# A change to a kernel

A Trainium2 kernel in Tile. Each change is traced through the code before it is run; then its result is given, and at the end why.

## The inputs

From the reference program:

~~~python
D_MODEL = 1024
BATCH = 1
SEQ = 128
DEPTH = 2
DEC_BATCH = 1
DEC_SEQ = 512
PAST_LEN = 128
GRID_W = 64
N_BRANCH = 4
BR_WIDTH = 512
EPS = 1e-6
Q_BLOCK = 128
CONV_K = 4
RW_HEADS = 8
RW_HEAD = 64
RW_DECAY_LORA = 64
RW_A_LORA = 64
RW_GN_EPS = 64e-5
RW_PRE = 3 * BR_WIDTH + RW_DECAY_LORA + RW_A_LORA
MLA_HEADS = 8
MLA_NOPE = 64
MLA_ROPE = 32
MLA_QK = MLA_NOPE + MLA_ROPE
MLA_V = 64
MLA_Q_RANK = 384
MLA_KV_RANK = 256
ROPE_THETA = 10000.0
SSD_HEADS = 8
SSD_HEAD_DIM = 64
SSD_GROUPS = 2
SSD_HPG = SSD_HEADS // SSD_GROUPS
SSD_STATE = 64
SSD_CHUNK = 128
SSD_CONV_DIM = BR_WIDTH + 2 * SSD_GROUPS * SSD_STATE
LRU_WIDTH = 512
LRU_BLOCKS = 8
LRU_BLOCK = LRU_WIDTH // LRU_BLOCKS
LRU_C = 8.0
IN_WIDTHS = (RW_PRE, BR_WIDTH, MLA_Q_RANK, MLA_KV_RANK + MLA_ROPE, BR_WIDTH, BR_WIDTH, SSD_CONV_DIM, 2 * SSD_HEADS, LRU_WIDTH, LRU_WIDTH, N_BRANCH * D_MODEL)
F32 = jnp.float32
kernel_name = 'hybrid_rwkv_mla_ssd_lru_diffusion_step'
~~~

The reference program's inputs, by name, type and shape:

~~~text
x_prompt: float32 [1, 128, 1024]
x_sample: float32 [1, 512, 1024]
cache_mla_ckv: float32 [1, 2, 128, 256]
cache_mla_krope: float32 [1, 2, 128, 32]
state_rwkv: float32 [1, 2, 2, 8, 64, 64]
state_ssd: float32 [1, 2, 2, 8, 64, 64]
state_lru: float32 [1, 2, 2, 512]
c: float32 [1, 1024]
c_ctx: float32 [1024]
ada_w: float32 [2, 1024, 3072]
ada_b: float32 [2, 3072]
norm_g: float32 [2, 1024]
w_in: float32 [2, 1024, 9776]
rw_mu: float32 [2, 1664]
rw_w0: float32 [2, 2, 512]
rw_w2: float32 [2, 2, 64, 512]
rw_a0: float32 [2, 2, 512]
rw_a2: float32 [2, 2, 64, 512]
rw_kk: float32 [2, 512]
rw_ka: float32 [2, 512]
rw_rk: float32 [2, 8, 64]
rw_ln_g: float32 [2, 512]
rw_ln_b: float32 [2, 512]
mla_qa_g: float32 [2, 384]
mla_q_up: float32 [2, 384, 768]
mla_kva_g: float32 [2, 256]
mla_kv_up: float32 [2, 256, 1024]
mla_qn_g: float32 [2, 96]
mla_kn_g: float32 [2, 96]
ssd_conv_w: float32 [2, 4, 768]
ssd_conv_b: float32 [2, 768]
ssd_dt_bias: float32 [2, 2, 8]
ssd_a_log: float32 [2, 2, 8]
ssd_d: float32 [2, 8]
ssd_norm_g: float32 [2, 512]
lru_conv_w: float32 [2, 4, 512]
lru_conv_b: float32 [2, 512]
lru_wa: float32 [2, 2, 8, 64, 64]
lru_ba: float32 [2, 2, 512]
lru_wx: float32 [2, 2, 8, 64, 64]
lru_bx: float32 [2, 2, 512]
lru_lambda: float32 [2, 2, 512]
w_branch: float32 [2, 4, 512, 1024]
w_out: float32 [2, 1024, 1024]
~~~

## The kernel

This version passes the check below. Parts that the changes do not touch are left out, as marked.

~~~python
import math
from contextlib import ExitStack
from itertools import chain
import numpy as np
import concourse.bass as bass
import concourse.tile as tile
from concourse import mybir
from concourse._compat import with_exitstack
F32 = mybir.dt.float32
F32R = mybir.dt.float32r
I32 = mybir.dt.int32
AF = mybir.ActivationFunctionType
ALU = mybir.AluOpType
AX = mybir.AxisListType
PSUM = bass.MemoryType.PSUM
DRAM = bass.MemoryType.DRAM
L = 2
D = 1024
TL, TC = 512, 128
T = TL + TC
PARTS = ((0, 384), (384, T))
C1 = math.exp(-0.5)
EPS = 1e-6
Z_RW, Z_RWG, Z_Q, Z_KV, Z_MG, Z_SG, Z_XBC, Z_LX, Z_LG, Z_MERGE = 0, 13, 17, 20, 22, 26, 30, 36, 40, 44
NZB = 76
ZFIRST = (Z_RW + 12, Z_RW + 4), (Z_RW + 12, Z_RW + 4, Z_RW, Z_RW + 8)
Z_KD = NZB
GATES = [*range(Z_RWG, Z_Q), *range(Z_MG, Z_XBC), *range(Z_LG, Z_MERGE)]
_PC = {}
# ... lines 30 to 35 left out
NPC = _n
_PR = {}
# ... lines 38 to 41 left out
NPR = _n
# ... lines 43 to 80 left out
_CPACK, _COFF, _EYE = shape_consts()
# ... lines 82 to 134 left out
OUT_SHAPES = {
# ... lines 136 to 142 left out
def lay_back(r):
    y = r["y"].reshape(D, T).T
    rw = r["o_rw"].reshape(L, 4, 2, 64, 2, 64).transpose(0, 4, 1, 2, 5, 3).reshape(1, L, 2, 8, 64, 64)
    ssd = r["o_ssd"].reshape(L, 2, 64, 2, 4, 64).transpose(0, 3, 1, 4, 5, 2).reshape(1, L, 2, 8, 64, 64)
    lru = r["o_lru"].transpose(0, 2, 3, 1).reshape(1, L, 2, 512)
    return tuple(np.ascontiguousarray(a) for a in (
        y[None, TL:], y[None, :TL], r["o_ckv"][None], r["o_krope"][None], rw, ssd, lru))
class K:
    def __init__(self, ctx, tc, a):
        self.ctx, self.tc, self.nc, self.a = ctx, tc, tc.nc, a
        nc = self.nc
        pool = lambda n, b, **k: ctx.enter_context(tc.tile_pool(name=n, bufs=b, **k))
# ... lines 155 to 162 left out
        cp = self.cst.tile([128, _CPACK.shape[1]], F32, name="cpack")
        nc.gpsimd.dma_start(out=cp, in_=a["consts"])
        self.c = {n: cp[:, o:o + w] for n, (o, w) in _COFF.items()}
    def thin(self, o, x, y, **kw):
        kw = {"start": True, "stop": True, **kw}
        for r in (slice(0, 64), slice(64, 128)):
            self.nc.tensor.matmul(o[r], x[:, r], y, **kw)
    def pd(self):
        return self.pb.tile([128, 2, 512], F32, name="pd", tag="d", bufs=self.pbn.get("d", 2))
    def ps(self, tag="s"):
        return self.pb.tile([128, 512], F32, name="ps", tag=tag, bufs=self.pbn[tag])
    def dn(self):
        self.flip = (self.flip + 1) % 3
        if self.more and self.flip:
            return self.ps("dn")
        return self.psd.tile([128, 512], F32, name="dn", tag="dn")
    def banks(self, name, **n):
        es = ExitStack()
        self.pb = es.enter_context(self.tc.tile_pool(name="ps" + name, bufs=1, space=PSUM, reuse_waits="tile"))
        self.pbn = n
        return es
    @staticmethod
    def v2(t):
        return t.rearrange("p (a b) -> p a b", a=2)
    def phase(self, name, side="left"):
        es = ExitStack()
        p = es.enter_context(self.tc.tile_pool(name=name, bufs=1, side=side, reuse_waits="tile"))
        return es, p
    def wtile(self, src, w, pool=None, tag=None):
        nc = self.nc
        raw = self.wp.tile([128, 1024], F32, name="raw", tag="raw", bufs=2)
        nc.sync.dma_start(out=raw[:, 0:w], in_=src)
        if pool:
            hi, lo = (pool.tile([128, w], F32R, name=tag + n, tag=tag + n, bufs=1) for n in "hl")
        else:
            hi = self.wp.tile([128, 1024], F32R, name="whi", tag="whi", bufs=2)
            lo = self.wp.tile([128, 1024], F32R, name="wlo", tag="wlo", bufs=2)
        nc.scalar.copy(hi[:, 0:w], raw[:, 0:w])
        nc.vector.tensor_tensor(out=lo[:, 0:w], in0=raw[:, 0:w], in1=hi[:, 0:w].bitcast(F32), op=ALU.subtract)
        return hi, lo
    def split(self, src, hi, lo, eng=None):
        self.nc.scalar.copy(hi, src)
        (eng or self.nc.vector).tensor_tensor(out=lo, in0=src, in1=hi.bitcast(F32), op=ALU.subtract)
    def mm3(self, out, w, x, first, last):
        for i, (wi, xi) in enumerate(((0, 0), (0, 1), (1, 0))):
            for o, sl in out:
                self.nc.tensor.matmul(o, w[wi], x[xi][:, sl], start=first and i == 0, stop=last and i == 2)
    def dense(self, wsrc, xs, nk, wt=None, woff=0, r=128):
        hi, lo = wt if wt else self.wtile(wsrc, nk * r)
        for h in range(2):
            t = self.dn()[0:r, 0:320]
            tok = slice(320 * h, 320 * h + 320)
            for kc in range(nk):
                if kc and kc % 4 == 0:
                    yield None, None
                sl = slice(woff + kc * r, woff + kc * r + r)
                self.mm3([(t, tok)], (hi[:, sl], lo[:, sl]), xs[kc], kc == 0, kc == nk - 1)
            yield t, tok
    def prefetch(self, l, blks, pool, tags):
        self.ahead = {b: self.wtile(self.a["w_in"][l, b].rearrange("p k c -> p (k c)"), 1024, pool, t) for b, t in zip(blks, tags)}
    def zs(self, l, blk):
        nc = self.nc
        u = self.wp.tile([128, T], F32, name="zst", tag="zst", bufs=2)
# ... lines 226 to 228 left out
        for t, tok in self.dense(w.rearrange("p k c -> p (k c)"), self.h, 8, r=r):
# ... lines 230 to 241 left out
    def zs_first(self, l, blks, order):
        nc = self.nc
        us = [self.wp.tile([128, T], F32, name="zst", tag="zst", bufs=2) for _ in range(2)]
        us += [self.zp.tile([128, 1024], F32, name="zst" + t, tag=t, bufs=1)[:, 0:T] for t in ("wo3h", "wo3l")[0:len(blks) - 2]]
# ... lines 246 to 262 left out
    def enqueue(self, *gens):
        self.bgq.extend(gens)
    def bg(self, n):
        self.due += n
        n, self.due = int(self.due), self.due % 1
        while n > 0 and self.bgq:
            try:
                next(self.bgq[0])
                n -= 1
            except StopIteration:
                self.bgq.pop(0)
    @staticmethod
    def mix(x, y, n):
        i = 0
        for _ in x:
            yield
            i += 1
            if i % n == 0:
                next(y, None)
        for _ in y:
            yield
    def flush(self, n=0):
        while len(self.bgq) > n:
            self.bg(1)
    def weave(self, *gens):
        due = [0.0] * len(gens)
        while True:
            for i, (g, rate) in enumerate(gens):
                due[i] += rate
                while due[i] >= 1:
                    due[i] -= 1
                    if g is None:
                        self.bg(1)
                    elif next(g, self) is self and i == 0:
                        return
    def z(self, l, blk):
        while (l, blk) not in self.zdone:
            self.bg(1)
        return self.zd[blk]
    def conditioning(self, es):
        nc = self.nc
        p = es.enter_context(self.tc.tile_pool(name="cond", bufs=1, reuse_waits="tile"))
        c = p.tile([128, 8, 32], F32, name="cond")
        nc.sync.dma_start(out=c, in_=self.a["cond"])
        s = self.cst.tile([128, 8, 32], F32, name="csil")
        nc.scalar.activation(out=s, in_=c, func=AF.Tanh, scale=0.5)
        nc.vector.tensor_scalar(out=s, in0=s, scalar1=0.5, scalar2=0.5, op0=ALU.mult, op1=ALU.add)
        nc.vector.tensor_tensor(out=s, in0=s, in1=c, op=ALU.mult)
        self.csil = s
    def params(self, l):
        nc = self.nc
        o = {}
        pc = self.lay.tile([128, NPC], F32, name="pcol", tag="pcol")
# ... lines 316 to 318 left out
        dv = self.lay.tile([128, 13 * 2 + 8 + 16], F32, name="pder", tag="pder")
# ... lines 320 to 331 left out
        sp = self.lay.tile([128, 16], F32, name="lsp", tag="lsp")
        with ExitStack() as es:
            tp = es.enter_context(self.tc.tile_pool(name="lspt", bufs=1, reuse_waits="tile"))
            self.softplus(sp[:, 0:8], o["lam"], [tp.tile([128, 8], F32, name=f"sp{i}") for i in range(4)], sign=-1.0)
# ... lines 336 to 339 left out
    def rows(self, l, o):
        nc = self.nc
        pr = self.lay.tile([128, NPR], F32, name="prow", tag="prow", bufs=1)
        for e in range(2):
            nc.gpsimd.dma_start(out=pr[64 * e:64 * e + 64], in_=self.a["prow"][l, e].partition_broadcast(64))
        for n, (s, w) in _PR.items():
            o[n] = pr[:, s:s + w]
        o["nA"] = self.lay.tile([128, 16], F32, name="nA", tag="nA")
        nc.scalar.activation(out=o["nA"], in_=o["alog"], func=AF.Exp)
        nc.vector.tensor_scalar(out=o["nA"], in0=o["nA"], scalar1=-1.0, scalar2=None, op0=ALU.mult)
    def rsqrt(self, out, x, scale, eps, pool):
        nc = self.nc
        v, t = (pool.tile(list(x.shape), F32, name="rq" + n, tag=f"rq{n}{x.shape[1]}", bufs=2) for n in "vt")
        nc.vector.tensor_scalar(out=v, in0=x, scalar1=0.5 * scale, scalar2=0.5 * eps, op0=ALU.mult, op1=ALU.add)
        nc.vector.tensor_scalar(out=out.bitcast(I32), in0=v.bitcast(I32), scalar1=-0.5, scalar2=float(0x5F3759DF - (1 << 22)), op0=ALU.mult, op1=ALU.add)
        e = nc.vector
        for _ in range(3):
            e.scalar_tensor_tensor(out=t, in0=out, scalar=-1.0, in1=out, op0=ALU.mult, op1=ALU.mult)
            e.tensor_tensor(out=t, in0=t, in1=v, op=ALU.mult)
            e.scalar_tensor_tensor(out=out, in0=t, scalar=1.5, in1=out, op0=ALU.add, op1=ALU.mult)
# ... lines 360 to 366 left out
        nc.vector.reciprocal(out=w, in_=w)
# ... lines 368 to 376 left out
    def ada(self, l, P, q, kp, p=None, bufs=2):
        nc = self.nc
        if "mod" not in P:
            P["mod"] = self.lay.tile([128, 24, 2], F32, name="mod", tag="mod")
            P["gs"] = self.lay.tile([128, 8, 2], F32, name="gs", tag="gs")
        mod, gs = P["mod"], P["gs"]
        w = (p or self.wp).tile([128, 1024], F32, name="raw", tag="raw", bufs=bufs)
# ... lines 384 to 388 left out
        if kp == 0:
            self.am = self.wp.tile([128, 256], F32, name="am", tag="am", bufs=1)
# ... lines 391 to 405 left out
    def squares(self, p, first, x, tok):
        nc = self.nc
        if first:
            nc.scalar.activation(out=self.sa[:, tok], in_=x[:, tok], func=AF.Square)
            return
        w = tok.stop - tok.start
        sq = p.tile([128, max(w, 384)], F32, name="sq", tag="sq", bufs=2)[:, 0:w]
        nc.scalar.activation(out=sq, in_=x[:, tok], func=AF.Square)
        nc.vector.tensor_tensor(out=self.sa[:, tok], in0=self.sa[:, tok], in1=sq, op=ALU.add)
    def norms(self, p, tok):
# ... lines 416 to 420 left out
        r = p.tile([128, 5], F32, name="r", tag="r", bufs=2)[:, 0:t1 - t0]
        self.rsqrt(r, ps[:, t0:t1], 1.0 / D, EPS, p)
        pb = self.ps("ad")
        for t in range(t0, t1):
            dg = p.tile([128, 128], F32, name="dg", tag="dg", bufs=2)
            nc.vector.tensor_scalar(out=dg, in0=self.c["ident"], scalar1=r[:, t - t0:t - t0 + 1], scalar2=None, op0=ALU.mult)
            nc.tensor.matmul(pb[:, (t - t0) * 128:(t - t0) * 128 + 128], self.c["ones"], dg, start=True, stop=True)
        nc.scalar.copy(self.rb[:, tok], pb[:, 0:tok.stop - tok.start])
    def new_h(self):
        self.h = [tuple(self.hp.tile([128, T], F32R, name="h" + n, tag="h" + n, bufs=8) for n in "hl") for _ in range(8)]
    def hprep(self, p, P, kc, x, s, m):
        nc = self.nc
        hh, hl = self.h[kc]
        t1 = p.tile([128, TL], F32, name="t1", tag="t1", bufs=2)[:, 0:s.stop - s.start]
        shift = P["mod"][:, kc, m:m + 1]
        nc.vector.scalar_tensor_tensor(out=t1, in0=x[:, s], scalar=P["gs"][:, kc, m:m + 1], in1=self.rb[:, s], op0=ALU.mult, op1=ALU.mult)
        nc.scalar.activation(out=hh[:, s], in_=t1, func=AF.Identity, bias=shift)
        nc.vector.scalar_tensor_tensor(out=hl[:, s], in0=t1, scalar=shift, in1=hh[:, s].bitcast(F32), op0=ALU.add, op1=ALU.subtract)
    def shifted(self, l, p, i, out):
        nc, P = self.nc, self.P
        u = p.tile([128, T], F32, name="u", tag="u", bufs=1)
        s = p.tile([128, T], F32, name="s", tag="us", bufs=1)
        nc.sync.dma_start(out=u, in_=self.z(l, Z_RW + i))
        nc.scalar.activation(out=out, in_=u, func=AF.Copy, scale=P["omm"][:, i:i + 1])
        nc.vector.tensor_tensor(out=s[:, 1:T - 1], in0=u[:, 0:T - 2], in1=u[:, 2:T], op=ALU.add)
        nc.vector.tensor_copy(s[:, 0:T:T - 1], u[:, 1:T - 1:T - 3])
        nc.vector.tensor_copy(s[:, TL - 1:TL + 1], u[:, TL - 2:TL + 2:3])
        nc.vector.scalar_tensor_tensor(out=out, in0=s, scalar=P["hmu"][:, i:i + 1], in1=out, op0=ALU.mult, op1=ALU.add)
    HALVES = ((0, 0, 4, 0), (1, 4, 6, 4)), ((0, 4, 6, 0), (1, 0, 4, 6))
    @staticmethod
    def unit(d, c):
        return ((0, c) if c < 4 else (1, c - 4)) if d == 0 else ((0, c) if c > 3 else (1, c + 6))
    @staticmethod
    def heads2():
        return [slice(64 * e, 64 * e + 64) for e in range(2)]
    def mm(self, o, x, y, start=True, stop=True):
        self.nc.tensor.matmul(o, x, y, start=start, stop=stop, skip_group_check=True)
    def rwkv(self, l, od):
# ... lines 459 to 461 left out
        self.wal = wl, al = p.tile([65, T], F32, name="wl"), p.tile([65, T], F32, name="al")
        nc.gpsimd.memset(wl[64:65], 1.0)
        nc.gpsimd.memset(al[64:65], 1.0)
        x = p.tile([128, T], F32, name="wax", tag="rwkk", bufs=1)
# ... lines 466 to 468 left out
        self.m65 = p.tile([128, 6, 65], F32, name="m65")
        nc.gpsimd.memset(self.m65, 1.0)
        nc.gpsimd.memset(self.m65[:, :, 0:1], 0.0)
        self.Q = [[p.tile([128, 10, 3, 64], F32, name=f"Q{i}{e}") for e in range(2)] for i in range(3)]
        for q in self.Q:
            for e, r in enumerate(self.heads2()):
                nc.gpsimd.tensor_copy(q[e][r, :, 1 + e], self.c["ident"][r, r].unsqueeze(1).broadcast_to([64, 10, 64]))
        self.nm = nm = p.tile([128, 2, 64], F32, name="nm")
# ... lines 477 to 479 left out
        H = [dict(pr=i, half=[None, None]) for i in range(4)]
        def run(gen, n):
            for _ in gen:
                self.bg(n)
# ... lines 484 to 489 left out
        end = iter(())
        for pr in range(4):
            side = {}
            def at(h0, g, n, every=1):
                for i in range(n):
                    side.setdefault(h0 + int(i * every), []).append(g)
# ... lines 496 to 512 left out
    def rw_pre(self, l, p, H):
        nc, P, pr = self.nc, self.P, H["pr"]
        r, k, v, kk = (p.tile([128, T], F32, name=n, tag="rw" + n, bufs=1) for n in ("r", "k", "v", "kk"))
# ... lines 516 to 519 left out
        lora = p.tile([65, 2, 2, 128], F32, name="lora", tag="lora", bufs=1)
# ... lines 521 to 525 left out
        n = p.tile([128, 10], F32, name="kn", tag="kn", bufs=2)
        self.rsqrt(n, ps[:, 0:10], 2.0, 2e-12, p)
        nb = p.tile([128, T], F32, name="nb", tag="us", bufs=1)
# ... lines 529 to 534 left out
                nc.tensor.transpose(t[:, i * 128:i * 128 + 128], nb[:, o:o + 128], self.c["ident"])
# ... lines 536 to 538 left out
    def rw_values(self, p, H):
        nc, hs = self.nc, self.heads2()
        V = H["V"] = p.tile([128, 10, 64], F32, name="V", tag="V", bufs=2)
        H["fb"] = p.tile([128, T], F32, name="fb", tag="fb", bufs=1)
        H["fac"] = p.tile([128, 8, 3], F32, name="fac", tag="fac", bufs=2)
        for c0, n in ((0, 8), (8, 2)):
            ps = self.ps()
            for c in range(c0, c0 + n):
                for e, r in enumerate(hs):
                    self.mm(ps[hs[1 - e], (c - c0) * 64:(c - c0) * 64 + 64], H["v"][r, c * 64:c * 64 + 64], self.c["ident"][r, r])
            nc.scalar.copy(V[:, c0:c0 + n].rearrange("p c i -> p (c i)"), ps[:, 0:n * 64])
        yield
    def rw_half(self, p, H, hf):
        nc, c, hs = self.nc, self.c, self.heads2()
        Q = self.Q[(2 * H["pr"] + hf) % 3]
        BK = p.tile([128, 10, 2, 64], F32, name="BK", tag="X", bufs=1)
        W = p.tile([128, 10, 3, 64], F32, name="W", tag="W", bufs=3)
        if hf == 0:
            H["Lu"] = p.tile([128, 32, 32], F32, name="Lu", tag="Lu", bufs=1)
# ... lines 558 to 589 left out
        if hf:
            bon = H["bon"] = p.tile([128, 10], F32, name="bon", tag="bon", bufs=2)
# ... lines 592 to 599 left out
    def rw_prep(self, p, H, d, c0, n, Ao, Ro, BK, hf):
# ... lines 601 to 605 left out
        th = p.tile([128, 2, 384], F32, name="th", tag="pp_th", bufs=1)[:, :, 0:w]
# ... lines 607 to 611 left out
        e, cs = (p.tile([128, 6, 65], F32, name=x, tag="pp_" + x, bufs=1)[:, 0:n] for x in ("e", "cs"))
# ... lines 613 to 617 left out
        A, B = cs, e
# ... lines 619 to 632 left out
        f = p.tile([128, T], F32, name="f", tag="us", bufs=1)[:, 0:w] if hf else fb
# ... lines 634 to 642 left out
    def rw_solve(self, p, H):
        nc, Lu, W = self.nc, H["Lu"], [h[1] for h in H["half"]]
        X = p.tile([128, 10, 2, 64], F32, name="X", tag="X", bufs=1).rearrange("p a b c -> p (a b c)")
# ... lines 646 to 664 left out
        T1, Z = (p.tile([128, 32, 32], F32, name=x, tag="Lu", bufs=1)[:, 0:20] if x == "T1" else
                 p.tile([128, 10, 2, 64], F32, name=x, tag="X", bufs=1).rearrange("p a b c -> p (a b c)")[:, 0:640].rearrange("p (a b) -> p a b", b=32)
# ... lines 667 to 689 left out
    def rw_chain(self, l, p, H):
        nc, pr, V, hs = self.nc, H["pr"], H["V"], self.heads2()
        on = H["on"] = p.tile([128, T], F32, name="on", tag="on", bufs=2).rearrange("p (c i) -> p c i", i=64)
        def pairs(x, s):
            return x[:, s:8 - s:7 - 2 * s] if s < 4 else x[:, s:(6 - s if s < 7 else None):7 - 2 * s]
        def state(s):
            S = [p.tile([128, 3, 64], F32, name=f"S{e}", tag=f"S{e}", bufs=2) for e in range(2)]
            for e, r in enumerate(hs):
                o = hs[1 - e]
                nc.gpsimd.tensor_copy(S[e][o, 0:2], pairs(V[o], s))
                if s in ctx:
                    nc.gpsimd.tensor_copy(S[e][o, 2], V[o, ctx[s][1]])
                if s in (0, 4):
                    nc.gpsimd.memset(S[e][r, 2], 0.0)
            return S
        ctx = {0: (1, 9), 1: (1, 8), 4: (0, 8), 5: (0, 9)}
        S = state(0)
        for e, r in enumerate(hs):
            nc.sync.dma_start(out=S[e][r, 0:2], in_=self.a["st_rw"][l, pr, r])
        for s in range(8):
# ... lines 710 to 719 left out
            xs = p.tile([128, 3, 64], F32, name="xs", tag="xs", bufs=2)
# ... lines 721 to 726 left out
            S1 = state(s + 1) if s < 7 else [p.tile([128, 3, 64], F32, name=f"S{e}", tag=f"S{e}", bufs=2) for e in range(2)]
# ... lines 728 to 732 left out
            un = p.tile([128, 3, 64], F32, name="un", tag="un", bufs=2)
# ... lines 734 to 758 left out
            S = S1
            yield
    def rw_end(self, l, p, H, od):
# ... lines 762 to 765 left out
        s1 = p.tile([128, 10], F32, name="s1", tag="s1", bufs=2)
# ... lines 767 to 770 left out
        q = p.tile([128, T], F32, name="gnq", tag="us", bufs=1)
# ... lines 772 to 776 left out
        s2 = p.tile([128, 10], F32, name="s2", tag="s2", bufs=2)
# ... lines 778 to 781 left out
        gate = p.tile([128, T], F32, name="gate", tag="rwv", bufs=1)
# ... lines 783 to 786 left out
        o32 = p.tile([128, T], F32, name="ro", tag="us", bufs=1)
# ... lines 788 to 797 left out
    def mla_heads(self, l, po):
# ... lines 799 to 801 left out
        qn = po.tile([128, 5, 8, 96], F32, name="qn")
        kn = po.tile([128, 6, 8, 96], F32, name="kn")
        vt = po.tile([128, 6, 512], F32, name="vt")
# ... lines 805 to 809 left out
        for k in range(3):
            q = p.tile([128, T], F32, name="ql", tag="ql", bufs=2)
            nc.sync.dma_start(out=q, in_=qd[k])
            sq = p.tile([128, T], F32, name="qsq", tag="qsq", bufs=2)
# ... lines 814 to 817 left out
            hi = p.tile([128, T], F32R, name=f"xgh{k}")
            lo = p.tile([128, T], F32R, name=f"xgl{k}")
# ... lines 820 to 824 left out
        r = p.tile([128, 5], F32, name="qr")
        r2 = p.tile([128, 5], F32, name="qr2")
# ... lines 827 to 833 left out
        for t in range(5):
            sl = slice(t * 128, t * 128 + 128)
            pd = self.pd()
            for k in range(3):
                for i, (x, w) in enumerate(((0, 0), (1, 0), (0, 1))):
                    for h in range(2):
                        nc.tensor.matmul(pd[:, h, 0:384], xg[k][x][:, sl], wq[k][w][:, h * 384:h * 384 + 384],
                                         start=k == 0 and i == 0, stop=k == 2 and i == 2)
            pq = pd[:, :, 0:384].rearrange("p a (h x) -> p a h x", x=96)
            sq = p.tile([128, 2, 4, 96], F32, name="qq", tag="qq", bufs=1)
            f = p.tile([128, 8], F32, name="qf", tag="qf", bufs=2)
# ... lines 845 to 850 left out
            for h in range(2):
                tt(out=o[:, 4 * h:4 * h + 4], in0=pq[:, h], in1=f[:, 4 * h:4 * h + 4].unsqueeze(2).broadcast_to([128, 4, 96]), op=ALU.mult)
            o = o[:, :, 64:96]
            if t < 4:
                self.rope(p, o, [x[:, t:t + 1].broadcast_to([128, 8, 32]) for x in rq])
            else:
                tt(out=o, in0=o, in1=P["qng"][:, 64:96].unsqueeze(1).broadcast_to([128, 8, 32]), op=ALU.mult)
            yield
        es1.close()
        es1, p = self.phase(f"mlak{l}")
        cT = [[p.tile([128, 768], F32R, name=f"ct{x}{k}") for k in range(2)] for x in range(2)]
        krot = p.tile([128, 6, 32], F32, name="krot")
        kr2 = p.tile([128, 6], F32, name="kr2")
        kr = p.tile([128, 6, 32], F32, name="kr")
        ms = p.tile([128, 6], F32, name="kvms")
        ms2 = p.tile([128, 6], F32, name="kvms2")
# ... lines 867 to 870 left out
        for k in range(2):
            kv = p.tile([128, T], F32, name="kv", tag="kv", bufs=2)
            nc.sync.dma_start(out=kv, in_=self.z(l, Z_KV + k))
            sq = p.tile([128, T], F32, name="kvsq", tag="kvsq", bufs=2)
# ... lines 875 to 879 left out
            self.split(kv, cT[0][k][:, 0:T], cT[1][k][:, 0:T])
            nc.tensor.transpose(pc[:, k * 128:k * 128 + 128], kv[:, TL:T], c["ident"])
        for t in range(5):
            self.thin(ssq[:, t:t + 1], sa[:, t * 128:t * 128 + 128], c["ones"][:, 0:1])
        self.rsqrt(ms[:, 0:5], ssq[:, 0:5], 1.0 / 256, EPS, p)
        tt(out=ms2, in0=ms, in1=ms, op=ALU.mult)
        ckv = p.tile([128, 256], F32, name="ckv")
        nc.scalar.activation(out=ckv, in_=pc[:, 0:256], func=AF.Copy, scale=ms[:, 4:5])
        nc.sync.dma_start(out=a["o_ckv"][l], in_=ckv)
        ckv = p.tile([128, T], F32, name="ckv2", tag="kv", bufs=2)[:, 0:256]
        nc.sync.dma_start(out=ckv, in_=a["ckv"][l])
        ps = self.ps()
        for k in range(2):
            nc.tensor.transpose(ps[:, k * 128:k * 128 + 128], ckv[:, k * 128:k * 128 + 128], c["ident"])
        for k in range(2):
            self.split(ps[:, k * 128:k * 128 + 128], cT[0][k][:, T:768], cT[1][k][:, T:768])
        kd = p.tile([32, T], F32, name="kd")
        nc.sync.dma_start(out=kd, in_=self.z(l, Z_KD)[0:32])
        ps = self.ps()
        for t in range(5):
            nc.tensor.transpose(ps[:, t * 32:t * 32 + 32], kd[:, t * 128:t * 128 + 128], c["ident"][0:32, 0:32])
        nc.scalar.copy(kr[:, 0:5].rearrange("p t x -> p (t x)"), ps[:, 0:160])
        nc.sync.dma_start(out=a["o_krope"][l], in_=kr[:, 4])
        nc.sync.dma_start(out=kr[:, 5], in_=a["krope"][l])
        sq = p.tile([128, 6, 32], F32, name="krsq")
# ... lines 905 to 907 left out
        self.rope(p, krot[:, 0:4], rk)
        tt(out=krot[:, 4:6], in0=kr[:, 4:6], in1=kng[:, 64:96].unsqueeze(1).broadcast_to([128, 2, 32]), op=ALU.mult)
        yield
        wk = [self.wtile(a["kv_up"][l, :, k], 1024, p, f"wk{k}") for k in range(2)]
        for t in range(6):
# ... lines 913 to 915 left out
            for k in range(2):
                for i, (x, w) in enumerate(((0, 0), (1, 0), (0, 1))):
                    for h in range(2):
                        nc.tensor.matmul(pd[:, h], cT[x][k][:, sl], wk[k][w][:, h * 512:h * 512 + 512],
                                         start=k == 0 and i == 0, stop=k == 1 and i == 2)
            s = t if t < 4 else 9 - t
            nc.scalar.activation(out=vt[:, s], in_=pd[:, 1], func=AF.Copy, scale=ms[:, t:t + 1])
            pk = pd[:, 0].rearrange("p (h x) -> p h x", x=64)
            sq = p.tile([128, 8, 64], F32, name="kq", tag="qq", bufs=1)
            f = p.tile([128, 8], F32, name="kf", tag="qf", bufs=2)
# ... lines 926 to 929 left out
            fm = p.tile([128, 8], F32, name="kfm", tag="kfm", bufs=2)
            ts(out=fm, in0=f, scalar1=ms[:, t:t + 1], scalar2=None, op0=ALU.mult)
            tt(out=kn[:, s, :, 0:64], in0=pk, in1=fm.unsqueeze(2).broadcast_to([128, 8, 64]), op=ALU.mult)
            tt(out=kn[:, s, :, 64:96], in0=krot[:, t].unsqueeze(1).broadcast_to([128, 8, 32]), in1=f.unsqueeze(2).broadcast_to([128, 8, 32]), op=ALU.mult)
        es1.close()
    def mla_attend(self, l, od):
# ... lines 936 to 939 left out
        g = p.tile([96, 1], F32, name="gqk")
        nc.vector.memset(g, 1.0)
        nc.vector.tensor_tensor(out=g[0:64], in0=self.P["qnc"][0:64], in1=self.P["knc"][0:64], op=ALU.mult)
        def turned(h):
            r = []
            for src, n, nm in ((qn, 5, "qT"), (kn, 6, "kT")):
                hi = p.tile([96, n * 128], F32R, name=nm + "h", tag=nm + "h", bufs=3)
                lo = p.tile([96, n * 128], F32R, name=nm + "l", tag=nm + "l", bufs=3)
                r.append((hi, lo))
            for (src, n), (hi, lo) in zip(((qn, 5), (kn, 6)), r):
                for t0, t1 in ((0, 4), (4, n)):
                    ps = self.ps()
                    for t in range(t0, t1):
                        nc.tensor.transpose(ps[0:96, (t - t0) * 128:(t - t0) * 128 + 128], src[:, t, h], c["ident"])
                    x, hx, lx = ps[0:96, 0:(t1 - t0) * 128], hi[:, t0 * 128:t1 * 128], lo[:, t0 * 128:t1 * 128]
                    if n == 5:
# ... lines 956 to 959 left out
                    if n == 6 and t1 == n:
                        self.turn[h] = r
                    yield
        def heads(hs):
            for h in hs:
                yield from turned(h)
        self.turn = {}
        yield from heads((0, 1))
        todo = heads(range(2, 8))
        S = {}
        units = [(hp, t, e) for hp in range(4) for t in range(5) for e in range(2)]
        keys = lambda t: range(5) if t < 4 else (5,)
        for i, u in enumerate(units[:2]):
            S[u] = self.scores(p, self.turn[u[2]], u[1])
            yield
        for i, (hp, t, e) in enumerate(units):
            if t == 0 and e == 0:
                gate = p.tile([128, T], F32, name="mg", tag="mg", bufs=1)
                nc.sync.dma_start(out=gate, in_=gd[hp])
            if t == 1 and e == 0:
                self.silu_sb(p, gate, "mo")
                o32 = p.tile([128, T], F32, name="mo", tag="mo", bufs=1)
            S[hp, t, e] = self.turn_p(p, *S[hp, t, e], len(keys(t)))
            yield
            if i + 2 < len(units):
                n = units[i + 2]
                h = 2 * n[0] + n[2]
                while h not in self.turn:
                    next(todo)
                S[n] = self.scores(p, self.turn[h], n[1])
# ... lines 990 to 992 left out
            if e == 1:
                if t % 4 == 0:
                    oT = self.ps("o")
                o = oT[:, t % 4 * 128:t % 4 * 128 + 128]
                k = 511 if len(keys(t)) > 1 else 0
                nc.vector.scalar_tensor_tensor(out=S[hp, t, 0][:, 0:2], in0=S[hp, t, 1][:, k:k + 2], scalar=0.0, in1=S[hp, t, 0][:, 0:2], op0=ALU.mult, op1=ALU.add)
                for j, kt in enumerate(keys(t)):
                    for x in range(2):
                        nc.tensor.matmul(o[64 * x:64 * x + 64], vt[:, kt, hp * 128 + 64 * x:hp * 128 + 64 * x + 64],
                                         S[hp, t, x][:, j * 128:j * 128 + 128], start=j == 0, stop=j == len(keys(t)) - 1)
                if t >= 3:
                    tok = slice(0, TL) if t == 3 else slice(TL, T)
                    nc.vector.tensor_tensor(out=o32[:, tok], in0=oT[:, 0:tok.stop - tok.start], in1=gate[:, tok], op=ALU.mult)
                yield
                if t == 4:
                    nc.sync.dma_start(out=od[:, hp], in_=o32)
        es.close()
    def silu_sb(self, p, g, tag="sth", bufs=1):
        nc = self.nc
        th = p.tile([128, T], F32, name="sth", tag=tag, bufs=bufs)
        nc.scalar.activation(out=th, in_=g, func=AF.Tanh)
        nc.vector.scalar_tensor_tensor(out=g, in0=th, scalar=1.0, in1=g, op0=ALU.add, op1=ALU.mult)
    def rope_gained(self, p, n):
        g = self.P[n + "ng"][:, 64:96].unsqueeze(1).broadcast_to([128, 4, 32])
        c, s = (p.tile([128, 4, 32], F32, name=f"rope{n}{x}") for x in "cs")
        v = lambda x: self.c[x].rearrange("p (t i) -> p t i", i=32)
        self.nc.gpsimd.tensor_tensor(out=c, in0=v("cos"), in1=g, op=ALU.mult)
        for o, i in ((0, 8), (8, 0), (16, 24), (24, 16)):
            self.nc.gpsimd.tensor_tensor(out=s[:, :, o:o + 8], in0=v("sin")[:, :, o:o + 8], in1=g[:, :, i:i + 8], op=ALU.mult)
        return c, s
    def rope(self, p, x, tabs):
        nc = self.nc
        cos, sin = tabs
        n = x.shape[1]
        s = p.tile([128, 8, 32], F32, name="rs", tag="rs", bufs=2)[:, 0:n]
        h = lambda v, g: v[:, :, 16 * g:16 * g + 16].rearrange("p n (a i) -> p n a i", a=2)
        for g in range(2):
            nc.vector.tensor_tensor(out=h(s, g), in0=h(x, g)[:, :, ::-1], in1=h(sin, g), op=ALU.mult)
        nc.vector.tensor_tensor(out=x, in0=x, in1=cos, op=ALU.mult)
        nc.vector.tensor_tensor(out=x, in0=x, in1=s, op=ALU.add)
    def scores(self, p, qk, t):
        nc = self.nc
        pd = self.pd()
        (qh, ql), (kh, kl) = qk
        s = slice(t * 128, t * 128 + 128)
        cuts = ((0, slice(0, 320)), (1, slice(320, 640))) if t < 4 else ((0, slice(640, 768)),)
        w = cuts[0][1].stop - cuts[0][1].start
        for b, sl in cuts:
            for i, (x, y) in enumerate(((qh, kh), (qh, kl), (ql, kh))):
                nc.tensor.matmul(pd[:, b, 0:w], x[:, s], y[:, sl], start=i == 0, stop=i == 2)
        view = pd[:, 0:len(cuts), 0:w]
        m = p.tile([128, 2], F32, name="m", tag="am", bufs=4)
        nc.vector.tensor_reduce(out=m[:, 0:1], in_=view, axis=AX.XY, op=ALU.max)
        scale = 96.0 ** -0.5
        nc.vector.tensor_scalar(out=m[:, 0:1], in0=m[:, 0:1], scalar1=-scale, scalar2=None, op0=ALU.mult)
        e = p.tile([128, 2, 320], F32, name="ae", tag="ae", bufs=2)[:, 0:len(cuts), 0:w]
        nc.scalar.activation(out=e, in_=view, func=AF.Exp, scale=scale, bias=m[:, 0:1], accum_out=m[:, 1:2])
        nc.vector.reciprocal(out=m[:, 1:2], in_=m[:, 1:2])
        nc.vector.tensor_scalar(out=e, in0=e, scalar1=m[:, 1:2], scalar2=None, op0=ALU.mult)
        return pd, e
    def turn_p(self, p, pd, e, n):
        nc = self.nc
        e = e.rearrange("p a b -> p (a b)")
        PT = p.tile([128, T], F32, name="aPT", tag="aPT", bufs=3)
        for i in range(n):
            nc.tensor.transpose(pd[:, i // 4, i % 4 * 128:i % 4 * 128 + 128], e[:, i * 128:i * 128 + 128], self.c["ident"])
        k = min(n, 4)
        nc.scalar.copy(PT[:, 0:k * 128], pd[:, 0, 0:k * 128])
        if n > 4:
            nc.vector.tensor_copy(PT[:, TL:T], pd[:, 1, 0:128])
        return PT
    def conv(self, u, acc, w, b, taps):
        nc = self.nc
        nc.scalar.activation(out=acc, in_=u, func=AF.Identity, scale=w(2), bias=b)
        for j in (0, 1, 3):
            o = j - 2
            for t0, t1 in ((0, TL), (TL, T)):
                a0, a1 = t0 + max(0, -o), t1 - max(0, o)
                nc.vector.scalar_tensor_tensor(out=acc[:, a0:a1], in0=u[:, a0 + o:a1 + o], scalar=w(j), in1=acc[:, a0:a1],
                                               op0=ALU.mult, op1=ALU.add)
    def ssd(self, l, od):
# ... lines 1074 to 1080 left out
        xn = p.tile([128, 5, 512], F32, name="xn")
        gn = p.tile([128, 5, 512], F32, name="gn")
        yt = p.tile([128, 5, 512], F32, name="yt")
        BC = [p.tile([128, T], F32, name=f"bc{i}") for i in range(2)]
        Bn = p.tile([128, 5, 128], F32, name="Bn")
        def turned(o, y):
            pd = self.pd()
            for t in range(5):
                nc.tensor.transpose(pd[:, t // 4, (t % 4) * 128:(t % 4) * 128 + 128], y[:, t * 128:t * 128 + 128], c["ident"])
            nc.scalar.copy(o[:, 0:4], pd[:, 0].rearrange("p (t x) -> p t x", t=4))
            nc.scalar.copy(o[:, 4], pd[:, 1, 0:128])
        dt = p.tile([128, 5, 16], F32, name="dt")
        nc.sync.dma_start(out=dt, in_=self.dtd)
        for i in range(2):
            nc.sync.dma_start(out=BC[i], in_=self.cv[4 + i])
        tri = p.tile([128, 2, 128], F32R, name="tri")
        nc.vector.tensor_copy(tri[:, 0], c["gt"])
        nc.vector.tensor_copy(tri[:, 1], c["lt"])
        dA = p.tile([128, 5, 16], F32, name="dA")
        tt(out=dA, in0=dt, in1=P["nA"].unsqueeze(1).broadcast_to([128, 5, 16]), op=ALU.mult)
        dAh = p.tile([128, 5, 16], F32R, name="dAh")
        dAl = p.tile([128, 5, 16], F32R, name="dAl")
# ... lines 1103 to 1105 left out
        ea = p.tile([128, 3, 5, 16], F32, name="ea")
        ps = self.ps()
        sums = ps[:, 0:240].rearrange("p (i t h) -> p i t h", t=5, h=16)
        for i, m, h in ((0, "le", slice(0, 8)), (0, "ge", slice(8, 16)), (1, "gt", slice(0, 8)), (1, "lt", slice(8, 16)), (2, "ones", slice(0, 16))):
            nc.tensor.matmul(sums[:, i, :, h], c[m], dA[:, :, h], start=True, stop=True)
        nc.scalar.activation(out=ea.rearrange("p i t h -> p (i t h)"), in_=ps[:, 0:240], func=AF.Exp)
        for b in range(4):
            u = p.tile([128, T], F32, name="cu", tag="cu", bufs=4)
# ... lines 1114 to 1116 left out
        raw = p.tile([128, 2, 256], F32, name="sst")
        nc.sync.dma_start(out=raw, in_=a["st_ssd"][l])
        zero = p.tile([128, 256], F32, name="sz")
        nc.gpsimd.memset(zero, 0.0)
        D_, V = {}, {}
        v8 = lambda x: x.rearrange("p (h i) -> p h i", i=64)
        b64 = lambda x: x.unsqueeze(2).broadcast_to([128, 8, 64])
        def operands(t, d):
            m = c["le" if d == 0 else "ge"]
            h8 = slice(8 * d, 8 * d + 8)
            if d == 0:
                pc = self.pd()
                for g in range(2):
                    r = slice(64 * g, 64 * g + 64)
                    nc.tensor.matmul(pc[:, g, 0:128], BC[0][r, t * 128:t * 128 + 128], BC[1][r, t * 128:t * 128 + 128], start=True, stop=True)
                cb = p.tile([128, 2, 2, 128], F32, name="cb", tag="cb", bufs=2)
                for e in range(2):
                    tt(out=cb[:, e], in0=pc[:, :, 0:128], in1=c["le" if e == 0 else "ge"].unsqueeze(1).broadcast_to([128, 2, 128]), op=ALU.mult)
                V["cb", t] = cb
                pt_(out=v8(yt[:, t]), in0=v8(xn[:, t]), in1=P["ssdd"].unsqueeze(2).broadcast_to([128, 8, 64]), op=ALU.mult)
            rh = [p.tile([128, 8, 128], F32R, name="rh" + n, tag="rh" + n, bufs=1) for n in "hl"]
            tt(out=rh[0], in0=m.unsqueeze(1).broadcast_to([128, 8, 128]), in1=dAh[:, t, h8].bitcast(F32).unsqueeze(2).broadcast_to([128, 8, 128]), op=ALU.mult)
            for h in range(8):
                nc.scalar.activation(out=rh[1][:, h], in_=m, func=AF.Copy, scale=dAl[:, t, 8 * d + h:8 * d + h + 1].bitcast(F32))
            xdt = p.tile([128, 512], F32, name="xdt", tag="xdt", bufs=2)
            tt(out=v8(xdt), in0=v8(xn[:, t]), in1=b64(dt[:, t, h8]), op=ALU.mult)
            xde = p.tile([128, 512], F32, name="xde", tag="xde", bufs=2)
            pt_(out=v8(xde), in0=v8(xdt), in1=b64(ea[:, 1, t, h8]), op=ALU.mult)
            V[t, d] = rh, xdt, xde
        def decays(t, d):
            rh, xdt, xde = V[t, d]
            sg = self.pd()
            for g in range(2):
                for i in range(2):
                    nc.tensor.matmul(sg[:, g], tri[:, d], rh[i][:, 4 * g:4 * g + 4].rearrange("p h l -> p (h l)"), start=i == 0, stop=i == 1)
            lm = p.tile([128, 2, 4, 128], F32, name="lm", tag="lm", bufs=2)
            nc.scalar.activation(out=lm.rearrange("p g h l -> p g (h l)"), in_=sg, func=AF.Exp)
            tt(out=lm, in0=lm, in1=V["cb", t][:, d].unsqueeze(2).broadcast_to([128, 2, 4, 128]), op=ALU.mult)
            V[t, d] = lm, xdt, xde
        def products(t, d):
            lm, xdt, xde = V.pop((t, d))
            if d == 0:
                V["py"] = self.ps()
# ... lines 1160 to 1164 left out
            for g in range(2):
                nc.tensor.matmul(pdn[64 * g:64 * g + 64, 0:256], Bn[:, t, 64 * g:64 * g + 64], xde[:, 256 * g:256 * g + 256], start=True, stop=True)
            D_[t, d] = p.tile([128, 256], F32, name="sdd", tag="sdd", bufs=10)
            nc.scalar.copy(D_[t, d], pdn[:, 0:256])
            if d:
                tt(out=yt[:, t], in0=py, in1=yt[:, t], op=ALU.add)
        S = {(4, 0): zero, (4, 1): zero, (0, 0): raw[:, 0], (3, 1): raw[:, 1]}
        def carried(t, d):
            s = S[t, d]
            pd = self.pd()
            for g in range(2):
                r = slice(64 * g, 64 * g + 64)
                nc.tensor.matmul(pd[:, g, 0:256], BC[1][r, t * 128:t * 128 + 128], s[r], start=True, stop=True)
            yo = p.tile([128, 2, 256], F32, name="yo", tag="yo", bufs=2)
            e = ea[:, 0, t, 8 * d:8 * d + 8]
            for g in range(2):
                tt(out=yo[:, g].rearrange("p (h i) -> p h i", i=64), in0=pd[:, g, 0:256].rearrange("p (h i) -> p h i", i=64),
                   in1=e[:, 4 * g:4 * g + 4].unsqueeze(2).broadcast_to([128, 4, 64]), op=ALU.mult)
            pt_(out=yt[:, t], in0=yt[:, t], in1=yo.rearrange("p g x -> p (g x)"), op=ALU.add)
            n = p.tile([128, 256], F32, name="sn", tag="sn", bufs=4)
            for g in range(2):
                r = slice(64 * g, 64 * g + 64)
                tt(out=n[r].rearrange("p (h i) -> p h i", i=64), in0=s[r].rearrange("p (h i) -> p h i", i=64),
                   in1=ea[r, 2, t, 8 * d + 4 * g:8 * d + 4 * g + 4].unsqueeze(2).broadcast_to([64, 4, 64]), op=ALU.mult)
            tt(out=n, in0=n, in1=D_[t, d], op=ALU.add)
            if t == 4:
# ... lines 1191 to 1193 left out
        def gate(b):
            u = p.tile([128, T], F32, name="cu", tag="cu", bufs=4)
            nc.sync.dma_start(out=u, in_=gd[b])
            return u
        units = [(t, d) for t in (4, 0, 1, 2, 3) for d in range(2)]
# ... lines 1199 to 1220 left out
        r5 = p.tile([128, 5], F32, name="r5")
# ... lines 1222 to 1230 left out
        for b in range(4):
            pd = self.pd()
            for t in range(5):
                nc.tensor.transpose(pd[:, t // 4, (t % 4) * 128:(t % 4) * 128 + 128], yt[:, t, b * 128:b * 128 + 128], c["ident"])
            o32 = p.tile([128, T], F32, name="so", tag="cu", bufs=4)
# ... lines 1236 to 1241 left out
    def lru(self, l, od):
# ... lines 1243 to 1249 left out
        fin = p.tile([128, 2, 4], F32, name="lfin")
        tl = lambda n, b=1: p.tile([128, T], F32, name=n, tag=n, bufs=b)
        def load(b):
            u, w = tl("lu"), p.tile([128, 4, 128], F32, name="lw", tag="lw", bufs=2)
            nc.sync.dma_start(out=u, in_=xd[b])
            nc.sync.dma_start(out=w, in_=a["lru_w"][l, b])
            return u, w
        def conved(u, w):
            xc = tl("lx", 2)
            self.conv(u, xc, lambda j: P["lcw"][:, j * 4 + b:j * 4 + b + 1], P["lcb"][:, b:b + 1], 4)
            return xc, w
# ... lines 1261 to 1265 left out
        for blk in range(4):
# ... lines 1267 to 1271 left out
            s2 = p.tile([128, 2, T], F32, name="l2", tag="l2", bufs=1)
# ... lines 1273 to 1320 left out
        t2 = p.tile([128, 2, T], F32, name="l2", tag="l2", bufs=1)
# ... lines 1322 to 1326 left out
            nc.tensor.transpose(ps[:, i * 16:i * 16 + 16], t[0:16, i * 128:i * 128 + 128], c["ident"][0:16, 0:16])
# ... lines 1328 to 1347 left out
    def merge(self, l, m, od, acc, p, mg=None):
        nc, a = self.nc, self.a
        om = []
        for k in range(4):
            o = p.tile([128, T], F32, name="om", tag="om", bufs=2)
            nc.sync.dma_start(out=o, in_=od[:, k])
            hi = p.tile([128, T], F32R, name="omh", tag="omh", bufs=4)
            lo = p.tile([128, T], F32R, name="oml", tag="oml", bufs=4)
            self.split(o, hi, lo)
            om.append((hi, lo))
        for j in range(8):
            th = p.tile([128, T], F32, name="th", tag="th", bufs=3)
# ... lines 1360 to 1362 left out
            x = acc[j] if m == 0 else p.tile([128, T], F32, name="mx", tag="mx", bufs=2)
# ... lines 1364 to 1375 left out
    def output(self, l, ys, mg, p, nP):
# ... lines 1377 to 1379 left out
        if not last:
            self.sa = p.tile([128, T], F32, name="sa")
            self.rb = p.tile([128, T], F32, name="rb")
            self.new_h()
        def prepared(part):
            tok = slice(*PARTS[part])
            self.norms(p, tok)
            yield
            for s, m in ((slice(tok.start, min(tok.stop, TL)), 0), (slice(TL, tok.stop), 1)):
                for kc in range(8 if s.stop > s.start else 0):
                    self.hprep(p, nP, kc, ys[kc], s, m)
                    yield
        prep = iter(())
        for part in range(2):
            tok = slice(*PARTS[part])
            for i, j in enumerate(range(8) if part == 0 else range(7, -1, -1)):
# ... lines 1396 to 1399 left out
                x = p.tile([128, 384], F32, name="res", tag="res", bufs=2)[:, 0:tok.stop - tok.start]
# ... lines 1401 to 1428 left out
def tile_hybrid_diffusion_step(ctx, tc, a):
# ... lines 1430 to 1433 left out
    k.xd = k.dr.tile([8, 128, T], F32, name="xd")
    k.zd = k.dr.tile([NZB + 1, 128, T], F32, name="zd")
    k.cv = k.dr.tile([6, 128, T], F32, name="cv")
    k.lud = k.dr.tile([2, 80, 32, 32], F32, name="lud")
    k.dtd = k.dr.tile([128, 5, 16], F32, name="dtd")
    od = [k.dr.tile([128, 4, T], F32, name=f"od{m}") for m in range(4)]
    ex, xp = k.phase("x", "right")
    xs = []
    for j in range(8):
        t = xp.tile([128, T], F32, name=f"x{j}")
# ... lines 1444 to 1446 left out
    hx, k.hp = k.phase("h0")
# ... lines 1448 to 1455 left out
    k.sa = xp.tile([128, T], F32, name="sa")
    k.rb = xp.tile([128, T], F32, name="rb")
# ... lines 1458 to 1473 left out
    for l in range(L):
# ... lines 1475 to 1511 left out
        ys = [xp.tile([128, T], F32, name=f"y{j}") for j in range(8)]
# ... lines 1513 to 1521 left out
        mg = [tuple(pg.tile([128, T], F32R, name=n, tag=n, bufs=8) for n in ("mgh", "mgl")) for _ in range(8)]
# ... lines 1523 to 1535 left out
_INS = ["x_prompt", "x_sample", "cache_mla_ckv", "cache_mla_krope", "state_rwkv", "state_ssd", "state_lru",
# ... lines 1537 to 1541 left out
def kernel(**inputs):
# ... lines 1543 to 1547 left out
    for n, v in arrays.items():
        a[n[3:-5]] = nc.dram_tensor(n, v.shape, mybir.dt.from_np(v.dtype), kind="ExternalInput").ap()
    for n, shape in OUT_SHAPES.items():
        a[n] = nc.dram_tensor(f"out_{n}_dram", shape, F32, kind="ExternalOutput").ap()
# ... lines 1552 to 1556 left out
~~~

## The check

Each version is built for the chip and then run in the instruction-level simulator with its race detector on. The run must end, and the outputs must be finite and agree with the reference within bounds. A version can fail by a data race, a semaphore race, a deadlock, NaN or inf, wrong values, a read of memory that it has not written, or a refusal by the build. The simulator fills memory that was never written with NaN and refuses most reads of bytes that still belong to an earlier tile. Tile gives a tile its slot at its first write; tiles of one tag take their slots in the order in which the code first writes them, while other ready work may be reordered; a deadlock over slots is found when the kernel is built. The race detector takes semaphore waits and drains, with what follows from them, as order. Queue order serves between TensorE's matmuls and transposes, except in the row-tile case below; on another engine it does not order a compute instruction's write after an earlier compute instruction's read, whatever the distance. It also counts as data races, when nothing orders them, two engines on one PSUM bank and 32-partition quadrant, reads included; two matmuls from different row tiles of one tiling mode into one bank and quadrant; and two Pool instructions in which different Q7 cores both read or both write the same 16 partitions, the cores being counted from each operand's start partition. A wait on an engine's compute instruction covers its earlier compute instructions. Most reads of SBUF or PSUM bytes last written under another tensor's name are refused, padding included.

## Change 1, to the kernel above

~~~diff
--- before.py
+++ after.py
@@ -966,11 +966,15 @@
         self.turn = {}
         yield from heads((0, 1))
         todo = heads(range(2, 8))
-        S = {}
+        S, r = {}, {}
         units = [(hp, t, e) for hp in range(4) for t in range(5) for e in range(2)]
         keys = lambda t: range(5) if t < 4 else (5,)
-        for i, u in enumerate(units[:2]):
-            S[u] = self.scores(p, self.turn[u[2]], u[1])
+        def scores(hp, t, e):
+            if e == 0:
+                r[hp, t] = p.tile([128, 2], F32, name="rs", tag="ar", bufs=3)
+            S[hp, t, e] = self.scores(p, self.turn[2 * hp + e], t, r[hp, t][:, e:e + 1])
+        for u in units[:2]:
+            scores(*u)
             yield
         for i, (hp, t, e) in enumerate(units):
             if t == 0 and e == 0:
@@ -986,23 +990,27 @@
                 h = 2 * n[0] + n[2]
                 while h not in self.turn:
                     next(todo)
-                S[n] = self.scores(p, self.turn[h], n[1])
+                scores(*n)
                 yield
             if next(todo, 1) is None:
                 yield
             if e == 1:
-                if t % 4 == 0:
+                if t % 2 == 0:
                     oT = self.ps("o")
-                o = oT[:, t % 4 * 128:t % 4 * 128 + 128]
-                k = 511 if len(keys(t)) > 1 else 0
-                nc.vector.scalar_tensor_tensor(out=S[hp, t, 0][:, 0:2], in0=S[hp, t, 1][:, k:k + 2], scalar=0.0, in1=S[hp, t, 0][:, 0:2], op0=ALU.mult, op1=ALU.add)
+                o, ro = (oT[:, i + t % 2 * 128:i + t % 2 * 128 + 128] for i in (0, 256))
+                k = 639 if len(keys(t)) > 1 else 0
+                nc.scalar.activation(out=S[hp, t, 0][:, 0:1], in_=S[hp, t, 1][:, k:k + 1], func=AF.Identity, scale=0.0, bias=S[hp, t, 0][:, 0:1])
                 for j, kt in enumerate(keys(t)):
                     for x in range(2):
                         nc.tensor.matmul(o[64 * x:64 * x + 64], vt[:, kt, hp * 128 + 64 * x:hp * 128 + 64 * x + 64],
                                          S[hp, t, x][:, j * 128:j * 128 + 128], start=j == 0, stop=j == len(keys(t)) - 1)
-                if t >= 3:
-                    tok = slice(0, TL) if t == 3 else slice(TL, T)
-                    nc.vector.tensor_tensor(out=o32[:, tok], in0=oT[:, 0:tok.stop - tok.start], in1=gate[:, tok], op=ALU.mult)
+                nc.tensor.transpose(ro, r[hp, t][:, 1:2].broadcast_to([128, 128]), c["ident"])
+                nc.tensor.transpose(ro[0:64], r[hp, t][:, 0:1].broadcast_to([128, 64]), c["ident"])
+                if t % 2 or t == 4:
+                    n = 256 if t < 4 else 128
+                    tok = slice((t + 1) * 128 - n, (t + 1) * 128)
+                    nc.vector.tensor_tensor(out=gate[:, tok], in0=oT[:, 256:256 + n], in1=gate[:, tok], op=ALU.mult)
+                    nc.vector.tensor_tensor(out=o32[:, tok], in0=oT[:, 0:n], in1=gate[:, tok], op=ALU.mult)
                 yield
                 if t == 4:
                     nc.sync.dma_start(out=od[:, hp], in_=o32)
@@ -1030,7 +1038,7 @@
             nc.vector.tensor_tensor(out=h(s, g), in0=h(x, g)[:, :, ::-1], in1=h(sin, g), op=ALU.mult)
         nc.vector.tensor_tensor(out=x, in0=x, in1=cos, op=ALU.mult)
         nc.vector.tensor_tensor(out=x, in0=x, in1=s, op=ALU.add)
-    def scores(self, p, qk, t):
+    def scores(self, p, qk, t, r):
         nc = self.nc
         pd = self.pd()
         (qh, ql), (kh, kl) = qk
@@ -1047,8 +1055,7 @@
         nc.vector.tensor_scalar(out=m[:, 0:1], in0=m[:, 0:1], scalar1=-scale, scalar2=None, op0=ALU.mult)
         e = p.tile([128, 2, 320], F32, name="ae", tag="ae", bufs=2)[:, 0:len(cuts), 0:w]
         nc.scalar.activation(out=e, in_=view, func=AF.Exp, scale=scale, bias=m[:, 0:1], accum_out=m[:, 1:2])
-        nc.vector.reciprocal(out=m[:, 1:2], in_=m[:, 1:2])
-        nc.vector.tensor_scalar(out=e, in0=e, scalar1=m[:, 1:2], scalar2=None, op0=ALU.mult)
+        nc.vector.reciprocal(out=r, in_=m[:, 1:2])
         return pd, e
     def turn_p(self, p, pd, e, n):
         nc = self.nc
@@ -1056,10 +1063,7 @@
         PT = p.tile([128, T], F32, name="aPT", tag="aPT", bufs=3)
         for i in range(n):
             nc.tensor.transpose(pd[:, i // 4, i % 4 * 128:i % 4 * 128 + 128], e[:, i * 128:i * 128 + 128], self.c["ident"])
-        k = min(n, 4)
-        nc.scalar.copy(PT[:, 0:k * 128], pd[:, 0, 0:k * 128])
-        if n > 4:
-            nc.vector.tensor_copy(PT[:, TL:T], pd[:, 1, 0:128])
+        nc.scalar.copy(PT[:, 0:n * 128], pd.rearrange("p a b -> p (a b)")[:, 0:n * 128])
         return PT
     def conv(self, u, acc, w, b, taps):
         nc = self.nc
~~~

### Trace

1. The hunks in order.
 - Setup: `S, r = {}, {}` and a nested `scores(hp, t, e)`. It allocates a [128, 2] tile, tag "ar", bufs=3, at e == 0, and passes column e to the method.
 - Loop: `oT` is taken at t = 0, 2, 4. `o` and `ro` are column windows of it. The DVE joining op becomes an ACT Identity with `k = 639`. Two transposes of broadcast `r` columns fill `ro`. The gating runs at t = 1, 3, 4 and also writes `gate`.
 - Method `scores`: the multiply of `e` goes, and the reciprocal lands in `r`.
 - `turn_p`: one ACT copy over both banks of `pd` replaces an ACT and a DVE copy.

2. Do the Python names hold? `turned` binds its own `r = []`, so `self.turn[h] = r` still stores operands. The nested `scores` calls `self.scores`, an attribute, so it does not call itself. In `(oT[:, i + t % 2 * 128:...] for i in (0, 256))` the `i` belongs to the generator expression, so the loop's `i` survives. `n` is a tuple until `scores(*n)` and is rebound to 256 or 128 only afterwards; a later trip that calls `scores(*n)` rebinds it first. For `units[:2]` the index `2 * hp + e` is 0 and 1, both turned by `heads((0, 1))`. Lines 936-939 are left out; nothing printed depends on an `r` there.

3. Can the "ar" slots run out or be overwritten too early? Number the pairs P = 5 hp + t. Before the loop r[0] gets both columns. Unit 0 (P=0, e=0) issues scores for unit 2, which allocates and writes r[1] column 0. Unit 1 writes r[1] column 1, then consumes r[0] in the transposes. Unit 2 starts r[2], and unit 3 consumes r[1]. Unit 4 starts r[3], which takes r[0]'s slot; r[0]'s last readers were issued at unit 1. The last pair, 19, is written at units 36 and 37 and read at unit 39. At most two are live against three slots, and every release stands earlier in the code than the write needing it. No cycle arises.

4. Are both columns of `r` written before being read? `reciprocal(out=r, in_=m[:, 1:2])` writes column e for e = 0 and 1 before the e == 1 branch. `m[:, 1:2]` comes from `accum_out`. The transposes read exactly columns 1 and 0. All accesses go through tile `rs`, so Tile orders DVE before PE.

5. What do the transposes produce? The Trainium skill on TensorE gives transpose as `out = in.T @ identity`. With the input [128 queries, 128 copies], out[m, q] = r[q, 1] on all 128 partitions. The second has a [128, 64] input and writes `ro[0:64]`, leaving r[q, 0] there. Head x occupies `o[64 * x:64 * x + 64]`, so partitions 0-63 get column 0 and 64-127 column 1. The orientation matches. Broadcast only repeats the free dimension with step 0; dim 0 still steps one partition. The output is fp32, as the input is. The identity is 128×128 with contraction 128, as an input of 64 columns needs.

6. Does the second transpose add onto the first, whose has-written bits are set? Adding would give r0 + r1 in partitions 0-63. A transpose in `turn_p` writes `pd` columns that the score matmuls had just set, so the builder's transpose must overwrite by its own flag; otherwise scores would be added into the probabilities. The same call is made here, so the second replaces the first. Both use contraction 128, hence one row tile, and TensorE queue order serves between them.

7. Does a start flag in the shared bank ruin an open sum? For t=0, x=0 writes partitions 0-63 and x=1 writes 64-127: separate quadrants, so `start=j == 0` of each leaves the other alone. The transposes come after `stop` at j=4. At t=1 new groups start at columns 128-255; the bits are cleared but t=0's finished data remains, since only bits are cleared by a first matmul. Nothing adds to columns 0-127 or 256-383 again. The finding is clean for t = 2, 3 and for t = 4 with one key.

8. Do the column and token ranges agree? t=1: n=256, tok 0:256, with `oT[:, 0:256]` holding t=0 and 1 and `oT[:, 256:512]` their reciprocals. t=3: tok 256:512 from the tile begun at t=2. t=4: n=128, tok 512:640, windows 0:128 and 256:384, both written. The highest column is 511, so one bank suffices. `o32` is fully covered before `dma_start(out=od[:, hp], in_=o32)`.

9. Could PE and DVE meet in the bank of `oT`? In t=0 no engine reads. At t=1 DVE reads after the transposes through tracked dependencies, and PE's next write is to a fresh "o" tile, whose reuse waits on those reads. The buffer count of "o" is on a left-out line, but even one slot has its readers issued before the next first write. Each multiply takes one PSUM operand and one SBUF operand, legal for VectorE.

10. Is `gate` ready and consistent? It is loaded at t=0, e=0, and `silu_sb` finishes writing at t=1, e=0, before the first multiply in t=1, e=1. The multiply into `gate[:, tok]` then the read of the same slice is a DVE read-after-write; the skill warns that this needs a semaphore, and Tile tracks it as a dependency on the tile. Each token range is scaled once. Tag "mo" gives `th` then `o32`; `th`'s last read in `silu_sb` precedes `o32`'s first write.

11. Is the Identity harmless? It computes 0·x + bias, where x is column 639 for n=5 or 0 for n=1. `turn_p` writes columns 0:640 or 0:128, so x is written and finite. The bias is the very element it writes; the value is unchanged. The removed DVE op had carried the dependency on two engines; both PT tiles now come from ACT.

12. Is the flattened `pd` read right? Columns 512:640 of the flat view are `pd[:, 1, 0:128]`, where i=4 was transposed. Crossing banks within one instruction is allowed by the skill's errata page on trn2. The transposes overwrite scores only after the max read and the Exp read, both tracked on `pd`.

13. Does removing the normalisation alter numbers? `e` is at most about 1, its row sum at least about 1, and scaling commutes with the sum over keys. Rounding moves only slightly. SBUF growth is three tiny slots.

14. The forecast is a pass. The riskiest new access is the pair of overlapping broadcast transposes into `ro`, closed by `nc.tensor.transpose(ro[0:64], ...)` overwriting in queue order as the `turn_p` transposes must. The residual doubt is a builder objection to the step-0 PE operand, which nothing printed supports.

Verdict before the run: it passes the check (chance of passing: 88 in 100).

### Result

The version passed the check.

## Why change 1 passed

A near version was refused by the build:

~~~text
AssertionError: matmul: the stationary operand (lhsT) lowers to [[2, 128], [1, 2], [0, 64]], which must be a [K, M] pattern with exactly one free dimension (got 3 dims including the partition dim); slice or rearrange lhsT so its free dims merge (the compiler back end: "RHS AP can only have one free dimension")
  line 1556, in kernel: tile_hybrid_diffusion_step(tc, a)
  line 1507, in tile_hybrid_diffusion_step: k.weave((k.mla_attend(l, od[1]), 1), (lru, 0.39), (None, 0.4 if l else 0.29))
  line 296, in weave: elif next(g, self) is self and i == 0:
  line 1007, in mla_attend: nc.tensor.transpose(ro, r[hp, t].unsqueeze(2).broadcast_to([128, 2, 64]), c["ident"])
~~~

From that version to this one:

~~~diff
--- before.py
+++ after.py
@@ -1005,5 +1005,6 @@
                         nc.tensor.matmul(o[64 * x:64 * x + 64], vt[:, kt, hp * 128 + 64 * x:hp * 128 + 64 * x + 64],
                                          S[hp, t, x][:, j * 128:j * 128 + 128], start=j == 0, stop=j == len(keys(t)) - 1)
-                nc.tensor.transpose(ro, r[hp, t].unsqueeze(2).broadcast_to([128, 2, 64]), c["ident"])
+                nc.tensor.transpose(ro, r[hp, t][:, 1:2].broadcast_to([128, 128]), c["ident"])
+                nc.tensor.transpose(ro[0:64], r[hp, t][:, 0:1].broadcast_to([128, 64]), c["ident"])
                 if t % 2 or t == 4:
                     n = 256 if t < 4 else 128
~~~

The place most likely to break is filling `ro` with one reciprocal row per head: partitions 0-63 need column 0 of `r`, partitions 64-127 column 1. The near version tried it in one call, `r[hp, t].unsqueeze(2).broadcast_to([128, 2, 64])`. The build refused: that operand lowers to `[[2, 128], [1, 2], [0, 64]]`, two free dimensions that cannot merge (step 1 over two columns, step 0 over 64 copies), while the stationary operand must have exactly one. The rule comes from the message.

The passing version gives each call one column: `r[hp, t][:, 1:2].broadcast_to([128, 128])` and `r[hp, t][:, 0:1].broadcast_to([128, 64])`. Each leaves a single step-0 free dimension. The first call fills all 128 partitions with column 1. The second rewrites `ro[0:64]` with column 0 and must replace, not add, which the passing values support. Both stand after the value matmuls of the unit, and the gating multiplies follow them.

Delaying the normalisation is sound because scaling by a query's reciprocal commutes with the sum over keys; `tensor_tensor` applies it to `gate[:, tok]` before the output product.

On a chip. No chip run of this version is shown, and a pass in the simulator leaves that open.

The trace in hindsight. The forecast was right. Step 5 decided the values: column 1 everywhere, column 0 on the lower half. Step 14's doubt, "a builder objection to the step-0 PE operand", is settled by the build: one step-0 free dimension is accepted, while a step-1 and a step-0 free dimension that cannot merge are not. Step 5 tested the broadcast only as "dim 0 still steps one partition" and did not count free dimensions, which is the rule the near version met. Step 6 rested on an inference from `turn_p` about the builder's flag; the values now support it.

To carry over. When a broadcast view becomes the data operand of a TensorE transpose, lower it to step and count pairs and check that exactly one free dimension remains after merging. When two such calls overlap in PSUM, check that the later one replaces the earlier.
